# A change to a kernel

A Trainium2 kernel in raw Bass. Each change is traced through the code before it is run; then its result is given, and at the end why.

## The inputs

From the reference program:

~~~python
D_MODEL = 1024
BATCH = 1
SEQ = 256
DEPTH = 2
CHUNK = 64
Q_BLOCK = 128
EPS = 1e-6
ML_HEADS = 4
ML_HD = 256
ML_W = ML_HEADS * ML_HD
ML_CONV = 4
GLA_HEADS = 4
GLA_DK = 64
GLA_DV = 128
GLA_WK = GLA_HEADS * GLA_DK
GLA_W = GLA_HEADS * GLA_DV
GLA_RANK = 16
GLA_TAU = 16.0
DSA_HEADS = 4
DSA_HD = 128
DSA_W = DSA_HEADS * DSA_HD
IDX_HEADS = 8
IDX_DIM = 64
TOPK_MAX = 256
REL_BUCKETS = 32
REL_MAX_DIST = 128
D_MIX = ML_W + GLA_W + DSA_W
COLUMN_LAYOUT = (
    ('ml_q', ML_W), ('ml_k', ML_W), ('ml_v', ML_W), ('ml_o', ML_W), ('ml_z', ML_W),
    ('ml_i', ML_HEADS), ('ml_f', ML_HEADS),
    ('gla_q', GLA_WK), ('gla_k', GLA_WK), ('gla_v', GLA_W), ('gla_a', GLA_RANK), ('gla_r', GLA_W),
    ('dsa_q', DSA_W), ('dsa_k', DSA_W), ('dsa_v', DSA_W), ('dsa_z', DSA_W),
    ('idx_q', IDX_HEADS * IDX_DIM), ('idx_k', IDX_DIM), ('idx_w', IDX_HEADS),
)
N_IN = sum(width for _, width in COLUMN_LAYOUT)
DEPTH_2 = 1
D_FF = 2816
A_HEADS = 8
A_HEAD_DIM = 64
def setup_inputs(seed=0):
    out = dict(first_inputs(seed))
    for name, value in second_inputs(seed + 1).items():
        if name != "x":
            out[name + "_2"] = value
    return out
def setup_inputs(seed=0):
    import zlib
    import numpy as np
    out = dict(_drawn_inputs(seed))
    spreads = {}
    factors = {'ml_conv_b': 6.504,
     'ml_b_i': 64.0,
     'ml_norm_g': 4.247,
     'gla_b_a': 8.0,
     'gla_norm_g': 6.184,
     'dsa_q_g': 8.0,
     'dsa_k_g': 8.0,
     'rel_bias': 3.843,
     'ffn1_norm_2': 3.202,
     'mix_norm_2': 3.166,
     'gmlp_ln_g_2': 8.0,
     'gmlp_ln_b_2': 51.002,
     'gmlp_b_s_2': 4.285,
     'b_gate_2': 8.0,
     'ffn2_norm_2': 3.488}
    for name, (base, spread) in spreads.items():
        noise = np.random.default_rng([zlib.crc32(name.encode()), seed]).standard_normal(out[name].shape)
        drawn = base * np.exp(spread * noise) if base else spread * noise
        out[name] = jnp.asarray(drawn.astype(out[name].dtype))
    for name, factor in factors.items():
        out[name] = (out[name] * factor).astype(out[name].dtype)
    return out
~~~

## The kernel

This version passes the check below. Parts that the changes do not touch are left out, as marked.

~~~python
from contextlib import ExitStack
import numpy as np
import concourse.bass as bass
from concourse import mybir
F32 = mybir.dt.float32
F32R = mybir.dt.float32r
I32 = mybir.dt.int32
ALU = mybir.AluOpType
ACT = mybir.ActivationFunctionType
AX_X = mybir.AxisListType.X
P = 128
D = 1024
T = 256
KT = D // P
LAYERS = 2
# ... lines 16 to 32 left out
FFN1_AT = LAYERS * LAYER_SLOTS
# ... lines 34 to 100 left out
FINAL = LAYERS + 3
FINAL_AT = (LAYERS + 1) * (KT // 2)
# ... lines 103 to 109 left out
def build(nc, d, out):
    ctx = ExitStack()
    with ctx:
# ... lines 113 to 151 left out
        mq = sb("mq", [P, 8, T])
        dec = sb("dec", [P, 4, 384])
        emr = sb("emr", [P, 4, T])
        pml = sb("pml", [P, 2, 384])
        rden = sb("rden", [P, T])
        wa = rden[:, :]
        tiny = sb("tiny", [P, 1])
        y = sb("y", [P, 16, T])
        xn = y[:, 0:8, :]
        rows = mq[:, 6, :]
        scaled = ex[:, 2:4, :]
        sqs = y[:, 8:16, :].rearrange("p a t -> p (a t)")
        biasm = y[:, 8:14, :].rearrange("p a t -> p (a t)").rearrange("p (u n) -> p u n", u=3)
        mk = dqk
        qe, ke = qke[:, 0, :, :, :], qke[:, 1, :, :, :]
        mv = qke[:, :, :, :, :].rearrange("p a b c t -> p (a b c t)").rearrange("p (s n) -> p s n", s=2)
        gat4 = gat[:, 0:1024].rearrange("p (e a n) -> p e a n", e=2, a=4)
        gax = gat[:, 1024:1536].rearrange("p (e a n) -> p e a n", e=2, a=2)
        gate = gat[:, :].rearrange("p (r t) -> p r t", r=6)
        G_I, G_F, G_E, G_CUM, G_M, G_FM = range(6)
        G_LF, G_A = G_F, G_I
        iq = mq[:, 0:4, :]
        relu4 = lg[:, :, :].rearrange("p a t -> p (a t)").rearrange("p (h n) -> p h n", h=4)
        pT = gs
        def branch_in(k):
            return y[:, 4 + k, :] if k < 4 else ps[k][:, T:2 * T]
        def branch(k, part):
            return ys[:, k, part, :] if k < 4 else xs[:, k - 4, part, :]
        def mix_values(s, h):
            tile = dqk[:, 0:4, :].rearrange("p a t -> p (a t)") if s else dv[:, :, :].rearrange("p s n -> p (s n)")
            at = h // 2 * 192 + h % 2 * 64
            return tile[:, at:at + P]
        def mix_value_tiles(s):
            tile = dqk[:, 0:4, :].rearrange("p a t -> p (a t)") if s else dv[:, :, :].rearrange("p s n -> p (s n)")
            return tile[:, 0:768].rearrange("p (r c n) -> p r c n", r=4, c=3)
        hot = emr[0:64, :, :].rearrange("p a t -> p (a t)")[:, 0:HOT]
        hot_r = ys[0:64, 2, :, :].rearrange("p a t -> p (a t)")[:, 0:HOT]
        rb_r, rb_hi = ys[0:64, 3, 0, 0:4], ys[0:64, 3, 0, 8:12]
        rows_r = ys[:, 0, :, :].rearrange("p a t -> p (a t)")
        dtok = y[:, 0:8, :].rearrange("p a t -> p (a t)").rearrange("p (r n) -> p r n", r=4)
        ps = [ctx.enter_context(nc.psum_tensor(f"ps{b}", [P, 512], F32)) for b in range(8)]
        var_ps, rms_ps = ps[7][:, 0:T], ps[7][:, T:2 * T]
        cum_ps = ps[5][:, :].rearrange("p (c t) -> p c t", c=2)
        def dvar_ps(w):
            return ps[R_GK % 4 if w else R_GV % 4][:, T:T + 8]
        def dfac_ps(w):
            return ps[R_GK % 4 if w else R_GV % 4][:, T + 8:T + 16]
        def xn_ps(k):
            return ps[4 + k // 2][:, k % 2 * T:(k % 2 + 1) * T]
        bias_rows = nc.dram_tensor("bias_rows", [4, P, HOT], F32)
        ident = const[:, C_ID:C_ID + P]
        ones = const[:, C_ONE:C_ONE + P]
        tri = const[:, C_TRI:C_TRI + P]
        names = """g_in const_in par_in par2_in rb_in bias_ps bias_sb bias_out bias_in pads hi y_hi y_lo x_f x_hi b_hi b_lo rest_in tap
        dve_steps act_steps pool_steps slots_used evac gated
        sq ssq var0 rms0 u_hi u_lo early xs_free sq_sum rms_last last_f x_g ffn_t ffn_u x_lo gatef gateln arow gateT gateT_ev iwT iwT_ev rows dec_d dec_e dec_m emr_in
        gl_ps gl_x gl_abs gl_ln gl_cum lev_d lev_e lev_q lev_k lev_ps lev_ev levx_ev
        gout gout_ev gsq gssq gvar grms idx_ps idx_relu idx_used pen
        dsq dvar drms k_scaled q_fac tokT dqk_in rows_hi rows_lo bias_r pick_in wa_in dl_ps dl dl_max dl_e dl_p dT dT_ev dpv dpv_ev
        conv_out conv_e mqk_in ms mp mnum num_ev den den_sq hsq hssq hvar hrms
        sum_out x_new ffn_e ffn_h a_ps a_max a_e a_p a_T a_T_ev a_pv a_pv_ev
        at_done m_pads wT_in wT_cut ln_in ge_t ge_e ge_done ln_v ln_r vln sg sg_done mo_e merged stored""".split()
        S = {n: sem(n) for n in names}
        slot_in = [sem(f"slot_in{s}") for s in range(RAW)]
        lo = [sem(f"lo{s}") for s in range(RAW)]
# ... lines 217 to 222 stand in the diff
            return r.rearrange("p (o t) -> p o t", o=1).broadcast_to((P, 2, T))
        block = ctx.enter_context(nc.Block())
        @block.sync
        def _(sp):
            def fetch(g, slot):
                p = g % LAYER_SLOTS
                if g < FFN1_AT and DQ_SLOT <= p < DQ_SLOT + 8:
                    first, q = slot - (p - DQ_SLOT) % 4, (p - DQ_SLOT) % 4
                    src = d["w"][first:first + 4, :, 2 * P * q:2 * P * (q + 1)].rearrange("j p n -> p j n")
                    sp.dma_start(raw[:, g % RAW, :].rearrange("p (j n) -> p j n", j=4), src)\
                        .then_inc(slot_in[g % RAW], 16)
                else:
                    sp.dma_start(raw[:, g % RAW, :], d["w"][slot]).then_inc(slot_in[g % RAW], 16)
            sp.dma_start(par[:, V_G:V_MG], d["par"][0][:, V_G:V_MG]).then_inc(S["g_in"], 16)
            fetch(0, 0)
            sp.dma_start(x[:, 4:KT, :], d["x"][:, 4:KT, :]).then_inc(x_in[1], 16)
            for g in range(1, RAW):
                fetch(g, g)
            sp.dma_start(const[:, C_LEV:], d["const"][:, C_LEV:]).then_inc(S["rest_in"], 16)
            sp.dma_start(par2[:], d["par2"]).then_inc(S["par2_in"], 16)
            def load_forget_weights(it):
                if it:
                    sp.wait_ge(S["gl_ps"], it)
                sp.dma_start(wa[ROW_GA:ROW_IW, :], d["par"][it][0:16, V_WA:V_END]).then_inc(S["wa_in"], 16)
            sp.wait_ge(S["pads"], 3)
            load_forget_weights(0)
            def stored_at(g):
                if g < FFN1_AT:
                    p = g % LAYER_SLOTS
                    return g + 4 if 50 <= p < 54 else g - 4 if 54 <= p < 58 else g
                for at in (FFN1_AT, FFN2_AT):
                    if at + 4 <= g < at + FFN_SLOTS - 2:
                        return g + (1, 1, -2)[(g - at - 4) % 3]
                return g
            def load_bias(it):
                sp.wait_ge(S["bias_out"], 16)
                sp.wait_ge(S["dvar"], it * 2 + 1)
                for u, (h0, nh, n, first) in enumerate(((0, 4, P, T - 1), (0, 2, T, P - 1), (2, 2, T, P - 1))):
                    src = bass.AP(bias_rows, h0 * P * HOT + first, [[HOT - 1, P], [P * HOT, nh], [1, n]])
                    sp.dma_start(biasm[:, u, :].rearrange("p (h n) -> p h n", h=nh), src)\
                        .then_inc(S["bias_in"], 16)
            for g in range(RAW, TOTAL_SLOTS):
                if g in (BIAS_AT, LAYER_SLOTS + BIAS_AT):
                    load_bias(g // LAYER_SLOTS)
                if g == LAYER_SLOTS:
                    load_forget_weights(1)
                sp.wait_ge(lo[g % RAW], g // RAW)
                fetch(g, stored_at(g))
            for k in range(0, KT, 2):
                if k < KT - 2:
                    sp.wait_ge(S["x_f"], FINAL_AT + k // 2 + 1)
                    if k == KT - 4:
                        sp.wait_ge(S["last_f"], 1)
                else:
                    sp.wait_ge(S["last_f"], 2)
                sp.dma_start(out[:, k:k + 2, :], xn[:, k:k + 2, :]).then_inc(S["stored"], 16)
            sp.wait_ge(S["stored"], 16 * (KT // 2))
        @block.gpsimd
        def _(pool):
            step = Steps(pool, S["pool_steps"])
            def split(p, reg=0, per=0):
                g = p + RING
                if not on_vector(p):
                    pool.wait_ge(S["hi"], reg * per + (g + 1))
                    if shares_ring(p, reg, per):
# ... lines 288 to 314 left out
            for it in range(LAYERS):
# ... lines 316 to 329 left out
                                       ALU.mult).then_inc(S["lev_k"], 1)
                jobs = {31: [(decay_mask, 0)], 33: [(decay_mask, 1)], 35: [(decay_mask, 2)],
                        37: [(decay_mask, 3)]}
                for lv in range(1, LEVELS + 1):
                    jobs.setdefault(16 + lv, []).append((level_keys, lv))
                def clear_rows():
                    pool.wait_ge(S["slots_used"], it * LAYER_SLOTS + 1)
                    pool.memset(rows_r.bitcast(F32), 0.0).then_inc(S["rows_hi"], 1)
                jobs[0] = [(clear_rows,)]
                for p in range(IN_SLOTS):
                    for job, *which in jobs.get(p, ()):
                        job(*which)
                    split(p, it, LAYER_SLOTS)
                for i in range(OUT_SLOTS):
                    split(IN_SLOTS + i, it, LAYER_SLOTS)
            def ffn(at, clear):
                for p in range(at, at + FFN_SLOTS):
                    if p + RING < TOTAL_SLOTS:
                        split(p)
                    if p - at in clear:
                        pool.memset(clear[p - at], 0.0).then_inc(S["m_pads"], 1)
            ffn(FFN1_AT, {6: mq[:, 0:2, :], 12: mq[:, 2:4, :], 18: mq[:, 4:6, :], 24: mq[:, 6:8, :],
                          30: mix_value_tiles(0)[:, :, 1, :], 36: mix_value_tiles(1)[:, :, 1, :]})
            pool.wait_ge(S["par2_in"], 16)
            wT = dec[:, :, :].rearrange("p a n -> p (a n)")[:, 0:1024].rearrange("p (g i) -> p g i", g=8)
            for p in range(MIX_AT, FFN2_AT):
                split(p)
                g = p - MIX_AT - 14
                if g == 0:
                    pool.wait_ge(S["wT_in"], 16)
                if 0 <= g < 8:
                    pool.tensor_tensor(wT[:, g, :], wT[:, g, :], tri, ALU.mult).then_inc(S["wT_cut"], 1)
            ffn(FFN2_AT, {})
            pool.wait_ge(S["x_g"], 3)
            pool.wait_ge(S["rms_last"], 1)
            pool.tensor_tensor(xn[:, KT - 3, :], xn[:, KT - 3, :], rms[:, 0:T], ALU.mult).then_inc(S["last_f"], 1)
            pool.tensor_tensor(xn[:, KT - 2:KT, :], xn[:, KT - 2:KT, :], both(rms[:, 0:T]), ALU.mult)\
                .then_inc(S["last_f"], 1)
        @block.scalar
        def _(act):
            step = Steps(act, S["act_steps"])
            act.dma_start(x[:, 0:4, :], d["x"][:, 0:4, :]).then_inc(x_in[0], 16)
            act.preload_act_table_set("natural_log_exp_and_others")
            for a in (0, 32):
                act.dma_start(rb[a:a + 32, :], d["rel"]).then_inc(S["rb_in"], 16)
                act.dma_start(hot[a:a + 32, :], d["hot"]).then_inc(S["rb_in"], 16)
            def log_and_exp():
                act.preload_act_table_set("natural_log_exp_and_others")
            def inverse_root(n, v, r, ready, count, done):
                act.wait_ge(ready, count)
                step(act.activation(r, v, ACT.Ln))
                act.activation(r, r, ACT.Exp, scale=-0.5).then_inc(done, 1)
            def root(v, r, ready, count, done):
                act.wait_ge(ready, count)
                act.activation(r, v, ACT.Sqrt).then_inc(done, 1)
            def split(p, reg=0, per=0):
                g = p + RING
                if p >= 0:
                    act.wait_ge(S["slots_used"], reg * per + (p + 1))
                act.wait_ge(slot_in[g % RAW], reg * (16 * per // RAW) + 16 * (g // RAW + 1))
                if shares_ring(p, reg, per):
                    for dst, src in shared_parts(g % RAW != 0):
                        ins = act.activation(dst(tiles(ring[:, 0, 0, :])), src(tiles(raw[:, g % RAW, :])), ACT.Copy)
                else:
                    ins = act.activation(ring[:, g % RING, 0, :], raw[:, g % RAW, :], ACT.Copy)
                ins.then_inc(S["hi"], 1)
# ... lines 396 to 402 stand in the diff
                for k in ks:
                    if n is None:
                        act.wait_ge(x_in[k // 4], 16)
                    else:
                        act.wait_ge(S["x_new"], n * N_UPDATES + (k // 2 + 1))
                    act.activation(xs[:, k, 0, :], x[:, k, :], ACT.Identity, scale=g[:, col + k:col + k + 1])\
                        .then_inc(S["u_hi"], 1)
            def factor(n):
                inverse_root(n, var_ps, rms[:, 0:T], S["var0"], n + 1, S["rms0"])
            def norm(n, g, col, used):
                for k in range(KT):
                    act.wait_ge(S["x_f"], n * (KT // 2) + (k // 2 + 1))
                    if k < KT - 1:
                        act.wait_ge(S["xs_free"], n * (KT - 1) + (k + 1))
                    else:
                        act.wait_ge(S["slots_used"], used)
                    act.activation(xs[:, k, 0, :], xn_ps(k), ACT.Identity, scale=g[:, col + k:col + k + 1])\
                        .then_inc(S["x_hi"], 1)
            act.wait_ge(S["g_in"], 16)
            early(None, par, V_G, range(4))
            split(-RING)
            act.dma_start(const[:, 0:C_LEV], d["const"][:, 0:C_LEV]).then_inc(S["const_in"], 16)
            early(None, par, V_G, range(4, KT))
            split(-RING + 1)
            act.dma_start(par[:, V_MG:], d["par"][0][:, V_MG:V_WA]).then_inc(S["par_in"], 16)
            split(-RING + 2)
            squares(0)
            split(-RING + 3)
            for h in range(4):
                act.wait_ge(S["bias_ps"], h + 1)
                act.activation(relu4[:, h, :], ps[4 + h][:, 0:HOT], ACT.Copy, scale=-1.0).then_inc(S["bias_sb"], 1)
            act.wait_ge(S["bias_sb"], 4)
            act.dma_start(bias_rows.ap().rearrange("h p n -> p h n"), relu4).then_inc(S["bias_out"], 16)
            for p in range(-RING + 4, 0):
                split(p)
            for it in range(LAYERS):
                act.wait_ge(S["par_in"], it * 16 + 16)
                def row_results():
                    act.wait_ge(S["early"], it * EARLY + 1)
                    act.activation(gate[0:4, G_I, :], rows[ROW_I:ROW_I + 4, :], ACT.Identity, bias=par[0:4, V_BI:V_BI + 1])
                    act.activation(gate[0:4, G_F, :], rows[ROW_F:ROW_F + 4, :], ACT.Identity, bias=par[0:4, V_BF:V_BF + 1])\
                        .then_inc(S["evac"], 1)
                def early_result(r):
                    act.wait_ge(S["early"], it * EARLY + r + 1)
                    act.sem_inc(S["evac"], 1)
                def evacuate(r):
                    act.wait_ge(S["slots_used"], it * LAYER_SLOTS + slots_until(r))
                    src = ps[r % 4]
                    if r < R_GQ:
                        ins = act.activation(dtok[:, r - R_DQ, :], src[:, :], ACT.Copy)
                    elif r < R_GK:
                        ins = act.activation(gq[:, r - R_GQ, :], src[:, 0:T], ACT.Copy, scale=0.125)
                    elif r < R_GV:
                        ins = act.activation(gk[:, r - R_GK, :], src[:, 0:T], ACT.Copy)
                    elif r < R_DV:
                        ins = act.activation(gv[:, r - R_GV, :], src[:, :], ACT.Copy)
                    elif r < R_MQ:
                        ins = act.activation(dv[:, r - R_DV, :], src[:, :], ACT.Copy)
                    elif r < R_MV:
                        m = r - R_MQ
                        if m >= 2:
                            act.wait_ge(S["mqk_in"], it * 16 + (m - 1))
                        ins = act.activation(ca[:, m % 2, :], src[:, 0:T], ACT.Identity,
                                             scale=par[:, V_CW + 4 * m + 3:V_CW + 4 * m + 4],
                                             bias=par[:, V_CB + m:V_CB + m + 1])
                    elif r < R_DZ:
# ... lines 469 to 522 left out
                def dsa_square(w, tt):
# ... lines 524 to 527 left out
                    for h in range(4):
                        c = 8 * w + 4 * tt + h
                        out = sqs[:, c * P:(c + 1) * P] if w else dtok[:, tt, h * P:(h + 1) * P]
# ... lines 531 to 546 left out
                def gla_square():
                    act.wait_ge(S["dl"], it * 3 + 3)
                    act.wait_ge(S["gout_ev"], it * 2 + 2)
                    act.activation(sqs[:, 0:1024], y[:, 0:4, :].rearrange("p a t -> p (a t)"), ACT.Square)\
# ... lines 551 to 659 left out
            act.wait_ge(S["x_new"], (LAYERS + 1) * N_UPDATES)
# ... lines 661 to 739 left out
            def branch_hi(k):
                if k < 4:
                    act.wait_ge(S["a_pv_ev"], k + 1)
                else:
                    act.wait_ge(S["sg_done"], k - 3)
                    act.wait_ge(S["xs_free"], (LAYERS + 1) * (KT - 1) + k - 3)
# ... lines 746 to 761 left out
            norm(LAYERS, gains2, U_MIX, MIX_AT + M_EARLY)
            for p in range(M_EARLY - 2, M_EARLY):
                split(MIX_AT + p)
            for r in range(M_EARLY):
                act.wait_ge(S["early"], LAYERS * EARLY + r + 1)
                act.sem_inc(S["evac"], 1)
            for p in range(M_EARLY, MIX_IN_SLOTS + GATE_SLOTS):
                if p == MIX_IN_SLOTS + GATE_SLOTS - 1:
                    for k in range(4, 8):
                        branch_hi(k)
                for r in m_results_at(p):
                    m_evacuate(r)
                for job, *which in jobs2.get(p, ()):
                    job(*which)
                split(MIX_AT + p)
            def merged(n):
                act.wait_ge(S["merged"], n + 1)
                if n >= YS:
                    act.wait_ge(S["slots_used"], MIX_OUT_AT + n - YS + 1)
                act.activation(ys[:, n % YS, 0, :], mq[:, n, :], ACT.Copy).then_inc(S["y_hi"], 1)
            for n in range(KT - 1):
                split(BRANCH_AT + n)
            act.wait_ge(S["at_done"], 1)
            for n in range(YS):
                merged(n)
            split(BRANCH_AT + KT - 1)
            for n in range(KT):
                if n < KT - 1:
                    split(MIX_OUT_AT + n)
                if n + YS < KT:
                    merged(n + YS)
            early(4, par2, U_F2)
            squares(4)
            split(FFN2_AT - 1)
            ffn(FFN2_AT, 4, FFN_TILES, True)
            log_and_exp()
            for k in range(KT - 3, KT):
                act.activation(xn[:, k, :], x[:, k, :], ACT.Identity, scale=gains2[:, U_FIN + k:U_FIN + k + 1])\
                    .then_inc(S["x_g"], 1)
            factor(FINAL)
        @block.vector
        def _(dve):
            step = Steps(dve, S["dve_steps"])
            tt, ts, stt = dve.tensor_tensor, dve.tensor_scalar, dve.scalar_tensor_tensor
            def flat(ap):
                return ap.rearrange("p a t -> p (a t)")
            def refine(v, r):
                step(tt(v, v, r, ALU.mult))
                step(tt(v, v, r, ALU.mult))
                step(stt(r, v, -3.0, r, ALU.add, ALU.mult))
            def mean_square(dst, src, n, done):
                ts(dst, src, 1.0 / n, EPS, ALU.mult, ALU.add).then_inc(done, 1)
            def split(p, reg=0, per=0):
                g = p + RING
                if on_vector(p):
                    dve.wait_ge(S["hi"], reg * per + (g + 1))
                    if shares_ring(p, reg, per):
                        for dst, src in shared_parts(g % RAW != 0):
                            ins = tt(dst(tiles(ring[:, 0, 1, :])), src(tiles(raw[:, g % RAW, :])),
                                     dst(tiles(ring[:, 0, 0, :])).bitcast(F32), ALU.subtract)
                        ins.then_inc(lo[g % RAW], 1)
                        return
                    tt(ring[:, g % RING, 1, :], raw[:, g % RAW, :], ring[:, g % RING, 0, :].bitcast(F32),
                       ALU.subtract).then_inc(lo[g % RAW], 1)
            def early_lo(n, g, col, first=False, ks=range(KT)):
                for k in ks:
                    dve.wait_ge(S["u_hi"], n * KT + (k + 1))
                    if first and k % 2 == 0:
                        dve.wait_ge(x_in[k // 4], 16)
                        dve.sem_inc(S["x_new"], 1)
                    stt(xs[:, k, 1, :], x[:, k, :], g[:, col + k:col + k + 1], xs[:, k, 0, :].bitcast(F32),
                        ALU.mult, ALU.subtract).then_inc(S["u_lo"], 1)
# ... lines 834 to 841 stand in the diff
            def factor(n, copy=False):
                dve.wait_ge(S["ssq"], n + 1)
                mean_square(var_ps, ps[4][:, 0:T], D, S["var0"])
                dve.wait_ge(S["rms0"], n + 1)
                v, r = var_ps, rms[:, 0:T]
                step(tt(v, v, r, ALU.mult))
                step(tt(v, v, r, ALU.mult))
                if copy:
                    stt(rms_ps, v, -3.0, r, ALU.add, ALU.mult)
                step(stt(r, v, -3.0, r, ALU.add, ALU.mult))
            def times_factor(dst, bank, scale):
                n = dst.shape[0]
                return stt(dst, ps[bank][0:n, 0:T], -0.5 * scale, rms[0:n, 0:T], ALU.mult, ALU.mult)\
                    .then_inc(S["early"], 1)
            def normed(n, pair):
                if pair < 3:
                    ins = tt(ps[4 + pair][:, :].rearrange("p (a t) -> p a t", a=2), x[:, 2 * pair:2 * pair + 2, :],
                             both(rms_ps), ALU.mult)
                else:
                    dve.wait_ge(S["x_f"], n * N_UPDATES + 3)
                    for k in range(6, 8):
                        ins = tt(xn_ps(k), x[:, k, :], rms_ps, ALU.mult)
                ins.then_inc(S["x_f"], 1)
            def norm_lo(n, g, col):
                for k in range(KT):
                    dve.wait_ge(S["x_hi"], n * KT + (k // 2 * 2 + 2))
                    stt(xs[:, k, 1, :], xn_ps(k), g[:, col + k:col + k + 1], xs[:, k, 0, :].bitcast(F32),
                        ALU.mult, ALU.subtract).then_inc(S["x_lo"], 1)
            def split_y(src, at, count):
                dve.wait_ge(S["y_hi"], count)
                tt(ys[:, at, 1, :], src, ys[:, at, 0, :].bitcast(F32), ALU.subtract).then_inc(S["y_lo"], 1)
            def update_x(n, slots, by):
                for b in range(4):
                    if b < 3:
                        dve.wait_ge(S["sum_out"], n * 3 + b + 1)
                    else:
                        dve.wait_ge(S["slots_used"], slots)
                    dst = flat(x[:, 2 * b:2 * b + 2, :])
                    ins = stt(dst, ps[4 + b][:, :], by, dst, ALU.mult, ALU.add)
                    ins.then_inc(S["x_new"], 1)
                dve.wait_ge(S["x_new"], n * N_UPDATES + 2 * N_UPDATES)
            dve.wait_ge(S["pads"], 2)
            dve.wait_ge(S["g_in"], 16)
            step(ts(gains[:, V_G:V_MG], par[:, V_G:V_MG], -0.5, None, ALU.mult))
            early_lo(0, par, V_G, True, range(4))
            split(-RING)
            early_lo(0, par, V_G, True, range(4, KT))
            split(-RING + 1)
            split(-RING + 2)
            add_squares(0)
            dve.wait_ge(S["par2_in"], 16)
            ts(gains2[:, 0:U_GAINS], par2[:, 0:U_GAINS], -0.5, None, ALU.mult)
            ts(gains2[:, U_B:U_END], par2[:, U_B:U_END], 0.5, None, ALU.mult)
            dve.wait_ge(S["rest_in"], 16)
            for a in (0, 32):
                ins = dve.tensor_copy(pick[a:a + 4, :, :].rearrange("p h n -> p (h n)"), const[0:4, C_SEL:C_SEL + 4 * P])
            ins.then_inc(S["pick_in"], 1)
            dve.wait_ge(S["const_in"], 16)
            dve.wait_ge(S["par_in"], 16)
            for it in range(LAYERS):
                def rows_lo():
                    dve.wait_ge(S["rows_hi"], it * 2 + 2)
                    rows2 = gate[0:4, G_M:G_FM + 1, :].rearrange("p r t -> p (r t)")
                    tt(rows_r[32:36, :], rows2, rows_r[0:4, :].bitcast(F32), ALU.subtract).then_inc(S["rows_lo"], 1)
                def layer_gains():
# ... lines 907 to 915 left out
                def gate_scan():
                    dve.wait_ge(S["gateln"], it + 1)
                    step(stt(gate[0:4, G_LF, :], gate[0:4, G_F, :], 0.0, gate[0:4, G_E, :], ALU.min, ALU.subtract))
                    step(dve.tensor_tensor_scan(gate[0:4, G_CUM, :], gate[0:4, G_LF, :], gate[0:4, G_LF, :], 0.0,
                                                ALU.add, ALU.min))
# ... lines 921 to 925 left out
                    tt(gate[0:4, G_FM, :], gate[0:4, G_CUM, :], gate[0:4, G_M, :], ALU.add).then_inc(S["arow"], 1)
# ... lines 927 to 936 left out
                def index_sum(p):
                    for e in range(2):
                        h = 2 * p + e
                        dve.wait_ge(S["idx_relu"], it * 8 + h + 1)
                        for k, (a, b) in enumerate(((0, P), (P, 3 * P))):
# ... lines 942 to 944 left out
                            else:
                                ins = stt(score[:, a:b], src, w, score[:, a:b], ALU.mult, ALU.add)
# ... lines 947 to 954 left out
                def forget_scan():
                    dve.wait_ge(S["gl_ln"], it + 1)
                    step(stt(gs[:, 0, :], gs[:, 0, :], 0.0, gs[:, 1, :], ALU.min, ALU.subtract))
                    for c in range(2):
                        row = gs[:, 0, c * T:(c + 1) * T]
                        ins = dve.tensor_tensor_scan(gb[:, c, :], row, row, 0.0, ALU.add, ALU.min)
# ... lines 961 to 982 left out
                def dsa_factors(w):
# ... lines 984 to 987 left out
                    step(stt(rp, v, -3.0, r, ALU.add, ALU.mult))
# ... lines 989 to 1033 left out
                def dsa_logit(u):
# ... lines 1035 to 1038 left out
                    for q in range(nh):
                        at = slice(q * n, (q + 1) * n)
                        f = q if u == 0 else 4 + 2 * (u - 1) + q
                        ins = stt(lg[:, u, at], ps[4 + u % 2][:, at], qf[:, f:f + 1], biasm[:, u, at],
                                  ALU.mult, ALU.add)
# ... lines 1044 to 1046 left out
                    step(tt(L, L, pen.rearrange("p (o n) -> p o n", o=1).broadcast_to((P, nh, n)), ALU.add))
# ... lines 1048 to 1057 left out
                def gla_mean():
                    dve.wait_ge(S["gssq"], it + 1)
                    ts(var[:, 0:512], ps[6][:, :], 1.0 / P, EPS, ALU.mult, ALU.add)
# ... lines 1061 to 1068 left out
                def convolve(m):
# ... lines 1070 to 1073 left out
                    for j in range(3):
                        late = 3 - j
                        ins = stt(dst[:, late:T], bank[:, 0:T - late], w[:, j:j + 1], dst[:, late:T],
                                  ALU.mult, ALU.add)
# ... lines 1078 to 1085 left out
                def conv_silu(m):
                    dve.wait_ge(S["conv_e"], it * 16 + m + 1)
                    dst = mq[:, m, :] if m < 8 else mk[:, m - 8, :]
                    stt(dst, ps[(R_MQ + m) % 4][:, T:2 * T], 1.0, ca[:, m % 2, :], ALU.add, ALU.mult).then_inc(S["mqk_in"], 1)
# ... lines 1090 to 1099 left out
                def ml_mean(g):
                    dve.wait_ge(S["hssq"], it * 2 + g + 1)
                    dve.wait_ge(S["den_sq"], it + 1)
                    stt(var[:, 0:512], ps[7][:, :], 1.0 / (4 * 2 * P), flat(emr[:, 2 * g:2 * g + 2, :]),
                        ALU.mult, ALU.add).then_inc(S["hvar"], 1)
# ... lines 1105 to 1112 left out
                def output_gate(r):
# ... lines 1114 to 1117 left out
                    if R_MO <= r < R_MZ:
                        i = 8 + r - R_MO
                        dve.wait_ge(S["num_ev"], it * 4 + (r - R_MO) // 2 + 1)
                        ins = stt(y[:, i, :], up, 1.0, y[:, i, :], ALU.add, ALU.mult)
                    else:
                        i = 4 + r - R_DZ if r < R_GR else r - R_GR if r < R_MO else 8 + r - R_MZ
                        step(stt(up, e, 1.0, ps[r % 4][:, 0:T], ALU.add, ALU.mult))
# ... lines 1125 to 1194 left out
            def ffn(at, n, h_done, y_done, last):
# ... lines 1196 to 1206 left out
                def product(f):
                    dve.wait_ge(S["ffn_e"], h_done + f + 1)
                    stt(ca[:, f % 2, :], ex[:, f % 2, :], 1.0, ca[:, f % 2, :], ALU.add, ALU.mult)\
# ... lines 1210 to 1248 left out
            ffn(FFN1_AT, 2, 0, LAYERS * OUT_SLOTS, False)
# ... lines 1250 to 1263 left out
            def gelu_in(c):
                dve.wait_ge(S["evac"], LAYERS * R_END + (12 if c < 2 else 16))
# ... lines 1266 to 1268 left out
                step(ts(t, t, GELU_A, 1.0, ALU.mult, ALU.add))
                tt(t, t, src, ALU.mult).then_inc(S["ge_t"], 1)
            def gelu_out(c):
# ... lines 1272 to 1274 left out
                step(stt(src, t, 1.0, src, ALU.add, ALU.mult))
            def layer_stats():
# ... lines 1277 to 1282 left out
                for c in range(2):
                    ins = ts(var[:, 2 + c:3 + c], rden[:, 17 + 2 * c:18 + 2 * c], 0.25, EPS, ALU.mult, ALU.add)
# ... lines 1285 to 1290 left out
            def layer_norm(c):
# ... lines 1292 to 1296 left out
                tt(gv[:, c, :], gv[:, c, :], ln[:, 512:1024], ALU.add).then_inc(S["vln"], 1)
            def spatial(pr):
# ... lines 1299 to 1302 left out
                step(tt(dst.rearrange("p (c i) -> p c i", c=2), src, b, ALU.add))
# ... lines 1304 to 1334 left out
            for c in range(N_UPDATES):
                normed(LAYERS, c)
# ... lines 1337 to 1340 left out
            norm_lo(LAYERS, gains2, U_MIX)
# ... lines 1342 to 1348 left out
            dve.wait_ge(S["evac"], LAYERS * R_END + 32)
            y_done = LAYERS * OUT_SLOTS + FFN_TILES
            def merge(n):
                dve.wait_ge(S["slots_used"], BRANCH_AT + n + 1)
                a, g = ps[n % 4][:, 0:T], ps[n % 4][:, T:2 * T]
                stt(dqk[:, n, :], dqk[:, n, :], 1.0, g, ALU.add, ALU.mult)
                step(stt(a, mq[:, n, :], 1.0, a, ALU.add, ALU.mult))
                tt(mq[:, n, :], a, dqk[:, n, :], ALU.add).then_inc(S["merged"], 1)
# ... lines 1357 to 1379 left out
        def _(pe):
            mm = pe.matmul
            def sum_squares(n):
# ... lines 1383 to 1386 left out
                for c in range(2):
                    last = mm(ps[4][:, 0:T], ones, sqs[:, c * T:(c + 1) * T], start=(c == 0), stop=(c == 1))
# ... lines 1389 to 1404 left out
            def around_squares(bank, slot, n):
                tile_product(bank, 0, slot, xs_part, range(KT // 2), final=False)
                sum_squares(n)
                tile_product(bank, 0, slot, xs_part, range(KT // 2, KT), first=False).then_inc(S["slots_used"], 1)
# ... lines 1409 to 1487 left out
            for it in range(LAYERS):
# ... lines 1489 to 1599 left out
                def gla_squares():
                    pe.wait_ge(S["gsq"], it + 1)
                    for c in range(2):
                        last = mm(ps[6 + c][:, :], ones, sqs[:, c * 512:(c + 1) * 512],
# ... lines 1604 to 1637 left out
                            last = mm(o[:, P:T], dv[:, s, v],
                                      pT[:, 1 + g, (2 * q + s) * P:(2 * q + s + 1) * P],
                                      start=(s == 0), stop=(s == 1))
                    last.then_inc(S["dpv"], 1)
                def ml_scores(h):
                    if h == 0:
                        pe.wait_ge(S["gvar"], it + 1)
                    else:
                        pe.wait_ge(S["mp"], it * 4 + h)
                    pe.wait_ge(S["mqk_in"], it * 16 + 16)
                    for c in range(2):
                        mm(ps[6][:, 0:T], mk[:, 2 * h + c, 0:P], mq[:, 2 * h + c, :],
                           start=(c == 0), stop=(c == 1))
                    for c in range(2):
                        last = mm(ps[6][:, T:3 * P], mk[:, 2 * h + c, P:T], mq[:, 2 * h + c, P:T],
                                  start=(c == 0), stop=(c == 1))
                    last.then_inc(S["ms"], 1)
                def ml_values(h):
                    pe.wait_ge(S["mp"], it * 4 + h + 1)
                    if h % 2 == 0:
                        evacuated(R_MV + 1 + h)
                    if h == 0:
                        pe.wait_ge(S["dpv_ev"], it * 2 + 2)
                    else:
                        pe.wait_ge(S["den"], it * 4 + h)
                        pe.wait_ge(S["num_ev"], it * 4 + h)
                    for o, lhs in ((ps[4][:, 0:T], lambda s: mv[:, s, 2 * h * P:(2 * h + 1) * P]),
                                   (ps[4][:, T:2 * T], lambda s: mv[:, s, (2 * h + 1) * P:(2 * h + 2) * P]),
                                   (ps[5][:, 0:T], lambda s: ones)):
                        mm(o, lhs(0), pml[:, h % 2, 0:T], start=True, stop=False)
                        last = mm(o[:, P:T], lhs(1), pml[:, h % 2, T:3 * P], start=False, stop=True)
                    last.then_inc(S["mnum"], 1)
                def ml_squares(g):
                    pe.wait_ge(S["hsq"], it * 2 + g + 1)
                    if g:
                        pe.wait_ge(S["hvar"], it * 2 + 1)
                    sq = mq[:, 4 * g:4 * g + 4, :].rearrange("p (h c) t -> p h c t", h=2)
                    for c in range(2):
                        last = mm(ps[7][:, :].rearrange("p (h t) -> p h t", h=2), ones, sq[:, :, c, :],
                                  start=(c == 0), stop=(c == 1))
                    last.then_inc(S["hssq"], 1)
                jobs = {7: [(index_columns,), (forget_gate,)],
                        8: [(index_logits, 0), (index_logits, 1)],
                        10: [(gate_columns,), (index_logits, 2), (index_logits, 3)],
                        12: [(spread_rows, 0)], 13: [(spread_rows, 1)],
                        14: [(dsa_across, 0, 0), (spread_rows, 2)], 15: [(spread_rows, 3)], 16: [(dsa_across, 0, 1)],
                        19: [(dsa_across, 1, 0)], 21: [(dsa_across, 1, 1)],
                        24: [(dsa_logits, 0)], 25: [(dsa_logits, 1)], 27: [(dsa_logits, 2)],
                        28: [(gla_out,)], 29: [(dsa_turn, 0)], 30: [(dsa_turn, 1), (gla_squares,)],
                        31: [(dsa_turn, 2)], 32: [(dsa_values, 0)], 34: [(dsa_values, 1)],
                        44: [(ml_scores, 0)], 45: [(ml_scores, 1)], 46: [(ml_values, 0)],
                        47: [(ml_scores, 2)], 48: [(ml_values, 1)], 49: [(ml_scores, 3)], 51: [(ml_values, 2)],
                        53: [(ml_values, 3)], 64: [(ml_squares, 0)], 68: [(ml_squares, 1)]}
                for lv in range(LEVELS + 1):
                    jobs.setdefault(18 + lv, []).insert(0, (level, lv))
                for p in range(IN_SLOTS):
                    done = results_at(p)
                    if p in VALUE_SLOTS:
                        r, q = VALUE_SLOTS[p]
                        if q == 0:
                            bank_free(r)
                            bank_free(r + 1)
                        arrived(p)
                        if r == EARLY:
                            pe.wait_ge(S["x_hi"], it * KT + 2 * q + 2)
                            pe.wait_ge(S["x_lo"], it * KT + 2 * q + 2)
# ... lines 1704 to 1712 stand in the diff
                                pe.wait_ge(S["q_fac"], it + 1)
                            arrived(p)
                            tile_product(early_bank(r) if r < EARLY else r % 4, 0, p, xs_part,
                                         freed=(r == EARLY - 1)).then_inc(S["slots_used"], 1)
                        if r == 1:
                            if it == 0:
                                opening()
                                bias_product()
                            else:
                                arrived(0)
                                arrived(1)
                                tile_product(0, 0, 0, xs_part, ready=early_ready(it), m=ROWS)\
                                    .then_inc(S["slots_used"], 2)
                    for job, *which in jobs.get(p, ()):
                        job(*which)
                pe.wait_ge(S["hvar"], it * 2 + 2)
                for i in range(OUT_SLOTS):
                    arrived(IN_SLOTS + i)
                    pe.wait_ge(S["y_lo"], it * OUT_SLOTS + (i + 1))
                    sum_slot(IN_SLOTS + i, i % YS, i == 0, i == OUT_SLOTS - 1)
            def here(n):
                pe.wait_ge(lo[n % RAW], n // RAW + 1)
            def ffn(at, n, h_done, y_done):
                here(at)
                here(at + 1)
                first_two((0, at), (1, at + 1), xs_part, early_ready(n))
                here(at + 2)
                around_squares(2, at + 2, n)
                here(at + 3)
                tile_product(3, 0, at + 3, xs_part).then_inc(S["slots_used"], 1)
                for f in range(2, FFN_TILES):
                    slot = at + 4 + 3 * (f - 2)
                    if f == 2:
                        pe.wait_ge(S["ffn_t"], h_done + 1)
                    else:
                        pe.wait_ge(S["y_lo"], y_done + f - 1)
                    here(slot)
                    tile_product(2 * (f % 2), 0, slot, xs_part).then_inc(S["slots_used"], 1)
                    here(slot + 1)
                    if f == 2:
                        pe.wait_ge(S["ffn_u"], h_done + 1)
                    tile_product(2 * (f % 2) + 1, 0, slot + 1, xs_part).then_inc(S["slots_used"], 1)
                    here(slot + 2)
                    if f == 2:
                        pe.wait_ge(S["y_lo"], y_done + 1)
                    sum_slot(slot + 2, (f - 2) % YS, f == 2, False)
                for f in range(FFN_TILES - 2, FFN_TILES):
                    slot = at + FFN_SLOTS - FFN_TILES + f
                    here(slot)
                    pe.wait_ge(S["y_lo"], y_done + f + 1)
                    sum_slot(slot, f % YS, False, f == FFN_TILES - 1)
            ffn(FFN1_AT, 2, 0, LAYERS * OUT_SLOTS)
            def m_evac(r):
                pe.wait_ge(S["evac"], LAYERS * R_END + r + 1)
            def scores2(h):
                m_evac(7)
                if h == 0:
                    pe.wait_ge(S["m_pads"], 4)
                if h >= 2:
                    pe.wait_ge(S["a_max"], h - 1)
                mm(ps[4 + h % 2][:, P:3 * P], mq[:, h, P:T], dqk[:, 4 + h // 2, :], start=True, stop=True)
                mm(ps[4 + h % 2][:, 0:P], mq[:, h, 0:P], dqk[:, 4 + h // 2, 0:P],
                   start=True, stop=True).then_inc(S["a_ps"], 1)
            def turn2(h):
                pe.wait_ge(S["a_p"], h + 1)
# ... lines 1778 to 1815 left out
            def m_bank_free(r):
                if r - 4 >= M_EARLY:
                    m_evac(r - 4)
                elif r >= 4:
                    pe.wait_ge(S["early"], LAYERS * EARLY + r - 4 + 1)
            for p in range(MIX_IN_SLOTS + GATE_SLOTS):
                slot = MIX_AT + p
                if 8 <= p < 16:
# ... lines 1824 to 1828 left out
                    if r == M_EARLY:
                        pe.wait_ge(S["x_hi"], LAYERS * KT + 2 * q + 2)
                        pe.wait_ge(S["x_lo"], LAYERS * KT + 2 * q + 2)
                    value_slot((r % 4, r % 4 + 1), slot, q)
                else:
                    r = m_results_at(p)[0]
                    if r == 2:
                        here(slot)
                        around_squares(2, slot, 3)
# ... lines 1838 to 1862 left out
            for k in range(KT):
                here(MIX_OUT_AT + k)
                pe.wait_ge(S["y_lo"], LAYERS * OUT_SLOTS + FFN_TILES + k + 1)
                sum_slot(MIX_OUT_AT + k, k % YS, k == 0, k == KT - 1)
            ffn(FFN2_AT, 4, FFN_TILES, LAYERS * OUT_SLOTS + FFN_TILES + KT)
            for b in range(N_UPDATES):
                pe.wait_ge(S["sq"], FINAL * N_UPDATES + b + 1)
                for a in range(2):
                    last = mm(ps[4][:, 0:T], ones, sqs[:, (2 * b + a) * T:(2 * b + a + 1) * T],
# ... lines 1872 to 1923 left out
def kernel(**a):
# ... lines 1925 to 1928 left out
    for n in range(LAYERS):
# ... lines 1930 to 1935 left out
    both = in_tiles(np.concatenate([a["w_branch_attn_2"][0], a["w_branch_gmlp_2"][0]], 0))
# ... lines 1937 to 1941 left out
    par = np.zeros((LAYERS + 1, P, V_END), np.float32)
    for n in range(LAYERS):
# ... lines 1944 to 1953 left out
    par[LAYERS, :, V_G:V_G + 8] = columns(a["ffn1_norm_2"][0])
# ... lines 1955 to 1971 left out
~~~

## The check

Each version is built for the chip and then run in the instruction-level simulator with its race detector on. The run must end, and the outputs must be finite and agree with the reference within bounds. A version can fail by a data race, a semaphore race, a deadlock, NaN or inf, wrong values, a read of memory that it has not written, or a refusal by the build. The simulator fills memory that was never written with NaN and refuses most reads of bytes that still belong to an earlier tile.

## Change 1, to the kernel above

~~~diff
--- before.py
+++ after.py
@@ -217,6 +217,8 @@
         x_in = [sem(f"x_in{c}") for c in range(2)]
         def early_bank(r):
             return (0, 0, 2, 3, 1, 0)[r]
+        def square_bank(n):
+            return ps[1 if n < LAYERS else 3][:, :]
         def tiles(slot):
             return slot.rearrange("p (k c) -> p k c", k=KT)
         def both(r):
@@ -396,7 +398,7 @@
             def squares(n, last=False):
                 for b in range(4):
                     act.wait_ge(S["x_new"], n * N_UPDATES + (b + 1))
-                    act.activation(ps[3][:, :] if b == 0 and not last else sqs[:, b * 512:(b + 1) * 512],
+                    act.activation(square_bank(n) if b == 0 and not last else sqs[:, b * 512:(b + 1) * 512],
                                    x[:, 2 * b:2 * b + 2, :].rearrange("p a t -> p (a t)"), ACT.Square)\
                         .then_inc(S["sq"], 1)
             def early(n, g, col, ks=range(KT)):
@@ -834,8 +836,8 @@
             def add_squares(n):
                 for b in range(1, 4):
                     dve.wait_ge(S["sq"], n * 4 + b + 1)
-                    ins = tt(ps[3][:, :] if b < 3 else sqs[:, 0:512], ps[3][:, :], sqs[:, b * 512:(b + 1) * 512],
-                             ALU.add)
+                    ins = tt(square_bank(n) if b < 3 else sqs[:, 0:512], square_bank(n),
+                             sqs[:, b * 512:(b + 1) * 512], ALU.add)
                     if b < 3:
                         step(ins)
                 ins.then_inc(S["sq_sum"], 1)
@@ -1704,9 +1706,9 @@
                         value_slot((r % 4, (r + 1) % 4), p, q, r < R_GQ)
                     else:
                         r = done[0]
-                        if r == 2:
+                        if r == 2 + (it > 0):
                             arrived(p)
-                            around_squares(2, p, it)
+                            around_squares(r, p, it)
                         elif r > 1:
                             bank_free(r)
                             if r == R_MQ:
~~~

### Trace

1. The hunks in order.
 - Hunk 1 adds `square_bank(n)`: PSUM `ps[1]` for n = 0, 1 (LAYERS is 2), `ps[3]` for n = 2 and up.
 - Hunk 2: the ScalarE `squares(n)` writes its b = 0 result there.
 - Hunk 3: the VectorE `add_squares(n)` accumulates there for b = 1, 2 and reads it for b = 3.
 - Hunk 4: on PE, the slot that carries `around_squares` stays r = 2 in layer 0 and becomes r = 3 in layer 1, with bank argument r.

2. Do writer and reader agree on the bank? Both take n. `squares(0)`, `add_squares(0)` and `around_squares(r, p, it)` at it = 0 give `ps[1]`; n = 1 gives `ps[1]`; the FFN calls (n = 2, n = 4) and the mix (n = 3) keep `ps[3]`. `last` skips the bank on ScalarE as before. The name is defined at build scope, after `early_bank`, and `ps` exists by then. Each operand is [P, 512] F32, one whole bank. The add has one PSUM and one SBUF input, which meets the Trainium skill's limit (PSUM Partial Sum Buffer) of one PSUM tensor input per VectorE instruction.

3. Layer 0: who else touches `ps[1]` while the squares live there? `early_bank` is (0, 0, 2, 3, 1, 0), so r = 0, 1 use bank 0, r = 2 bank 2, r = 3 bank 3, r = 4 bank 1. The squares product stays at r = 2. `sum_squares` sits between the two halves of that product and consumes `sqs[:, 0:512]`, the b = 3 output of `add_squares`, which raises `sq_sum`. That last add is also the last read of `ps[1]`. The wait inside `sum_squares` is left out, but n is passed as before. r = 4 writes `ps[1]` two slots later on the same PE queue. `bias_product` feeds `ps[4 + h]`. The body of `opening()` is left out; the layer-1 counterpart writes only bank 0 with m=ROWS.

4. Layer 1: is `ps[1]` idle when `squares(1)` writes it? ScalarE waits `x_new` ≥ 1·4 + 1, which counts VectorE's `update_x`. That follows `sum_out`, hence the out slots, whose PE side waits `y_lo`. The layer's last results in the r % 4 banks are read by `evacuate` on ScalarE's own queue or by `output_gate` on VectorE, and they make the y rows which `y_lo` follows. The out slots accumulate in `ps[4 + b]`, as `update_x` reads. So bank 1 has no pending reader or writer, on the same chain that protected bank 3.

5. Layer 1, PE order: p = 1 gives the rows product in bank 0, r = 2 is a plain product in `early_bank(2)` = 2, and r = 3 is `around_squares(3, …)` in bank 3. Could r = 3 overwrite the squares? They are now in bank 1, so no. r = 4 goes to bank 1 after `sum_squares` on the same queue. Had layer 1 kept bank 3, r = 4 would be fine but r = 3 would collide; the two halves of the edit match.

6. Does r = 3 lose a needed wait? It no longer calls `bank_free(3)`. Bank 3's former readers are layer 0's results, finished before the `y_lo` waits of PE's out slots (step 4), just as bank 2 needed no `bank_free(2)` before. Operands: the rows product has `ready=early_ready(it)`, so xs is complete by then.

7. Does r = 2 gain a wait that cannot be met before `sum_squares`? `factor(1)` waits `ssq`, and the early results need its rms, so a wait on an early evacuation at r = 2 would close a cycle. `bank_free` is left out. The printed sibling `m_bank_free` waits only for r ≥ 4, and bank 2 has no earlier user in this layer.

8. Does `arrived(3)` in layer 1 depend on work behind `factor(1)`? Slot 3 of the new layer is split at p = 63 − RING if a layer has 60 slots. The opening loop `range(-RING + 4, 0)` shows RING of at least 5, so that p lies among the previous layer's out slots, before its end. The condition `2 + (it > 0)` leaves layer 0 at r = 2.

9. Counts: `around_squares` raises `slots_used` once at its end, the plain branch once too. In layer 1 slots 2 and 3 each still give one. `ssq`, `sq` and `sq_sum` totals do not change. `freed=(r == EARLY - 1)` concerns r = 5 if EARLY is 6, so swapping r = 2 and r = 3 does not touch it.

10. Weighing: no fault is met in printed lines. The riskiest new access is ScalarE's write of `ps[1]` in `squares(1)`, closed by `act.wait_ge(S["x_new"], n * N_UPDATES + (b + 1))`; its reuse by r = 4 is closed by PE order behind `sum_squares`. The remaining doubt is the unseen `opening()` and `bank_free(2)`. The forecast is a pass.

Verdict before the run: it passes the check (chance of passing: 85 in 100).

### Result

The version passed the check. It also gave the right result on a Trainium2 chip.

## Why change 1 passed

A near version failed with a data race:

~~~text
PsumBankConflict: PSUM bank conflict (core 0): PE WRITE(ps3) and the earlier DVE READ(ps3) both use PSUM bank 3, partitions 0-31, and nothing orders them: the earlier instruction is DVE instruction #373 and engine PE is only synchronized with DVE instructions through #370.
Prior Instruction I-5172 : DVE TensorTensor wait:S[sq]>=8 out=[dt.float32@y_set+2048:[[4096, 128], [1, 512]]] in=[dt.float32@ps3_set:[[512, 128], [1, 512]], dt.float32@y_set+3584:[[4096, 128], [1, 512]]] op=AluOpType.add  update:S[sq_sum]++1
[cut]
~~~

From that version to this one:

~~~diff
--- before.py
+++ after.py
@@ -218,4 +218,6 @@
         def early_bank(r):
             return (0, 0, 2, 3, 1, 0)[r]
+        def square_bank(n):
+            return ps[1 if n < LAYERS else 3][:, :]
         def tiles(slot):
             return slot.rearrange("p (k c) -> p k c", k=KT)
@@ -397,5 +399,5 @@
                 for b in range(4):
                     act.wait_ge(S["x_new"], n * N_UPDATES + (b + 1))
-                    act.activation(ps[3][:, :] if b == 0 and not last else sqs[:, b * 512:(b + 1) * 512],
+                    act.activation(square_bank(n) if b == 0 and not last else sqs[:, b * 512:(b + 1) * 512],
                                    x[:, 2 * b:2 * b + 2, :].rearrange("p a t -> p (a t)"), ACT.Square)\
                         .then_inc(S["sq"], 1)
@@ -835,6 +837,6 @@
                 for b in range(1, 4):
                     dve.wait_ge(S["sq"], n * 4 + b + 1)
-                    ins = tt(ps[3][:, :] if b < 3 else sqs[:, 0:512], ps[3][:, :], sqs[:, b * 512:(b + 1) * 512],
-                             ALU.add)
+                    ins = tt(square_bank(n) if b < 3 else sqs[:, 0:512], square_bank(n),
+                             sqs[:, b * 512:(b + 1) * 512], ALU.add)
                     if b < 3:
                         step(ins)
~~~

The riskiest place is layer 1. PE now calls `around_squares(r, p, it)` with r = 3, and its first half, `tile_product(bank, 0, slot, xs_part, range(KT // 2), final=False)`, writes bank 3 before `sum_squares(n)` runs. That half is meant to run while VectorE is still adding squares, so the squares must not sit in that bank.

`return ps[1 if n < LAYERS else 3][:, :]` keeps them apart. For n = 1 the ScalarE write and all three VectorE adds use `ps[1]`. PE's next early result for bank 1 is r = 4 (`early_bank`), issued after `sum_squares`, which likely waits on `sq_sum` (its opening lines are left out).

The near version still had `ps[3][:, :]` in `squares` and `add_squares`. Its message names a PE write of `ps3` against the DVE add with `wait:S[sq]>=8` and `update:S[sq_sum]++1`. That is n = 1, b = 3: 1·4 + 3 + 1 = 8. The PE instruction is not printed; it is likely the first half of r = 3. In the earlier passing kernel, the product around `sum_squares` was r = 2 in bank 2, clear of the squares in bank 3.

The rule comes from the message and from the Trainium skill's PSUM page: two engines may not touch one bank and quadrant at once. This version passed in the simulator and gave the right result on a chip.

The trace in hindsight. The forecast was right. Step 5 decided it: squares in bank 1, r = 3 in bank 3, and "r = 3 would collide" had bank 3 been kept, which the near version's message confirms.

Step 8 is false twice. "if a layer has 60 slots": the PE jobs at 64 and 68 run inside `range(IN_SLOTS)`, so a layer has at least 69 slots before the out slots; slot 3 is split at LAYER_SLOTS + 3 − RING, not 63 − RING. "shows RING of at least 5": `range(-RING + 4, 0)` may be empty, so it does not show that.

Step 2 also has a false point. It lists `around_squares(r, p, it)` at it = 0 among the calls that give `ps[1]`, but that call takes its bank from its first argument, bank 2 there, and does not call `square_bank`. Only the ScalarE `squares` and the VectorE `add_squares` do.

Steps 3, 6 and 7 rested on left-out bodies (`sum_squares`, `opening`, `bank_free`). The run settles the doubts about `opening` and `bank_free(2)` for this version.

To carry over. When a PE product that runs around a reduction moves to another PSUM bank, check that bank against the one where the other engines still accumulate, for each layer index, and find PE's first write to the accumulation bank after the reduction.
